# Hybrid block of gated recurrent attention and windowed pooling with final normalisation

A Trainium2 kernel in raw Bass, and a series of changes to it. Each change is traced through the code, then its result is given.

The kernel streams 88 weight blocks, and each float32 block is split by the scalar queue into a high part, in `w_hi` or for the last eight blocks in `wo0_hi` and `wo1_hi`, and by the vector queue into a remainder, in `w_lo` or in `wo0_lo` and `wo1_lo`; the tensor queue then runs three matmuls per pair of operands. Each of 216 projection units fills one of four `acc` banks, raises `acc_done`, and is copied out by scalar activations that raise `acc_read`. Between those units the tensor queue interleaves the attention of the previous head in the `misc`, `lev` and `small` banks, and `gated_o` on the vector queue writes that head's result to `a_hi` and `a_lo`, raising `a_done` twice a head. A mix loop, a pooling loop, a down projection with `merge` and an output projection with residual and row normalisation follow. All order between engines, and most order between dependent vector operations, comes from counting semaphores.

## The inputs

The reference program's inputs, by name, type and shape:

~~~text
x: float32 [1, 1024, 1024]
meta_tokens: float32 [16, 1024]
norm_w: float32 [1, 1024]
w_in: float32 [1, 1024, 8192]
b_in: float32 [1, 8192]
lb_logits: float32 [2, 1024]
hg_norm_w: float32 [1, 1024]
pool_w: float32 [1, 4, 256, 256]
pool_scale: float32 [1, 1024]
w_down_hg: float32 [1, 1024, 1024]
w_down_pool: float32 [1, 1024, 1024]
w_out: float32 [1, 1024, 1024]
final_norm_w: float32 [1024]
~~~

## The kernel

This version passes the check below. Parts that the changes do not touch are left out, as marked.

~~~python
from contextlib import ExitStack
import concourse.bass as bass
from concourse import mybir
ALU = mybir.AluOpType
ACT = mybir.ActivationFunctionType
AX = mybir.AxisListType
F32 = mybir.dt.float32
F32R = mybir.dt.float32r
U8 = mybir.dt.uint8
ds = bass.ds
P = 128
D = 1024
NK = D // P
SEQ = 1024
META = 16
L = META + SEQ
HEADS = 8
CHUNKS = SEQ // P
LEVELS = 7
HALF = 512
WINDOWS = (2, 4, 8, 16)
EPS = 1e-6
Q, F, V, G, U, PG, MH, MP = range(8)
WITH_META = ((0, 348), (348, 346), (694, 346))
NO_META = ((META, HALF), (META + HALF, HALF))
BLK_TAIL, BLK_MIX, BLK_POOL, BLK_DOWN, BLK_OUT, BLKS = 36, 40, 56, 72, 80, 88
U_TAIL, U_MIX, U_POOL, U_DOWN, U_OUT, UNITS = 88, 96, 128, 184, 200, 216
# ... lines 28 to 30 left out
def stream_order():
    order = []
    for j in range(HEADS):
        order += [("in", 8 * F + j), ("in", 8 * V + j), ("in", 8 * Q + j)]
        if j:
            order.append(("in", 8 * G + j - 1))
    order += [("in", 8 * MP + n) for n in range(4)] + [("in", 8 * G + HEADS - 1)]
    order += [("in", 8 * MP + n) for n in range(4, 8)]
    for n in range(8):
# ... lines 40 to 45 left out
    return order
def after(eng, sem, count):
    if not isinstance(count, int) or count > 0:
        eng.wait_ge(sem, count)
def first_unit(j):
    return 0 if isinstance(j, int) and j == 0 else j * 10 - 2
def first_block(j):
    return 0 if isinstance(j, int) and j == 0 else j * 4 - 1
class Steps:
    def __init__(self, eng, sem):
        self.eng, self.sem, self.base, self.n = eng, sem, 0, 0
    def mark(self, instruction):
        instruction.then_inc(self.sem, 1)
        self.n += 1
    def settle(self):
        self.eng.wait_ge(self.sem, self.base + self.n)
    def enter(self, i, i0, per):
        self.start = self.base + self.n
        self.base, self.n = (i - i0) * per + self.start, 0
    def leave(self, per, times):
        assert self.n == per, (self.n, per)
        self.base, self.n = self.start + per * times, 0
def hybrid_block(nc, x, meta, norm_w, wstream, pool_w, b_in, lb_logits, hg_norm_w, pool_scale, final_norm_w, out):
    names = ExitStack()
    with names:
        sem_names = [
# ... lines 72 to 75 left out
            "prepared", "v_tr", "v_copied", "level_mm", "level_done", "k_tr", "k_copied", "kv_mm",
            "state_done", "o_mm", "o_squared", "o_mean", "o_rstd", "o_normed", "o_tr", "a_done", "gate_done",
            "smp_stored0", "smp_stored1", "part_made", "part_stored0", "part_stored1",
            "pooled_done", "pgate_done", "pw_loaded", "pw_hi_done", "pw_lo_done", "c_done",
            "spill_loaded0", "spill_loaded1", "merged_done",
            "fnw_loaded", "xr_loaded0", "xr_loaded1", "z_done", "z_squared", "z_mean", "z_rstd",
            "row_done", "row_stored0", "row_stored1", "vec_step", "act_step",
        ]
        S = {n: names.enter_context(nc.semaphore(n)) for n in sem_names}
        here = [16512]
        def at(name, shape, dtype, offset=None):
            size = 4 if dtype != U8 else 1
            for n in shape[1:]:
                size *= n
            if offset is None:
                offset = here[0]
                here[0] += (size + 31) // 32 * 32
            return nc.alloc_sbuf_tensor_at(name, shape, dtype, offset=offset), offset
# ... lines 94 to 101 left out
        cur, _ = at("cur", [P, 3, 8], F32)
        lb, _ = at("lb", [P, HEADS], F32)
        one_minus_lb, _ = at("one_minus_lb", [P, HEADS], F32)
        hgw, _ = at("hgw", [P, HEADS], F32)
        psc, _ = at("psc", [P, NK], F32)
        logits, _ = at("logits", [P, 2, HEADS], F32)
        lexp, _ = at("lexp", [P, 2, HEADS], F32)
        lmax, _ = at("lmax", [P, HEADS], F32)
        x_ss, _ = at("x_ss", [P, 16], F32)
        x_ms, _ = at("x_ms", [P, 16], F32)
# ... lines 112 to 182 left out
        acc = [names.enter_context(nc.psum_tensor(f"acc{n}", [P, HALF], F32)) for n in range(4)]
        lev = names.enter_context(nc.psum_tensor("lev", [P, HALF], F32))
        misc = [names.enter_context(nc.psum_tensor(f"misc{n}", [P, HALF], F32)) for n in range(2)]
        small = names.enter_context(nc.psum_tensor("small", [P, HALF], F32))
        VM, KM, KVM = slice(128, 256), slice(256, 384), slice(384, 512)
        h_banks = ((misc[0], misc[1]), (lev, small))
        smp_dram = nc.dram_tensor("smp_spill", [NK, 2, P, HALF], F32, kind="Internal").ap()
        part_dram = nc.dram_tensor("part_spill", [NK, 2, P, HALF], F32, kind="Internal").ap()
# ... lines 191 to 197 left out
        def tile_of(i):
            return (META, 0) if i == 0 else (P, META + (i - 1) * P)
        def level_view(t, m, h):
            return t.rearrange("p (b h j) -> p b h j", h=2, j=1 << m)[:, :, h, :]
        def tree_at(m):
            if m == 0:
                return fg[:, :], META
            lo = sum(L >> n for n in range(1, min(m, 5))) + sum(SEQ >> n for n in range(5, m))
            with_meta = m <= 4
            n = (L if with_meta else SEQ) >> m
            return tree[:, lo:lo + n], (META >> m) if with_meta else 0
        block = names.enter_context(nc.Block())
        @block.sync
        def _(sp):
# ... lines 212 to 223 left out
            for t in range(CHUNKS):
                sp.wait_ge(S["row_done"], t + 1)
                sp.dma_start(out[t * P:(t + 1) * P, :], row[:, t % 2, :]).then_inc(row_stored[t % 2], 16)
            for s in range(2):
                sp.wait_ge(row_stored[s], 16 * (CHUNKS // 2))
        @block.gpsimd
        def _(pool):
# ... lines 231 to 257 left out
            def o_rstd(r):
                pool.wait_ge(S["o_mean"], r + 1)
                pool.tensor_tensor(o_rs[:, :], o_ms[:, :], minus_half[:, 0:CHUNKS], ALU.pow).then_inc(S["o_rstd"], 1)
            with pool.Fori(0, HEADS - 1) as r:
                o_rstd(r)
            def store_smp(n, u):
                for h in range(2):
                    pool.wait_ge(S["acc_read"], u + h + 1)
                    pool.dma_start(smp_dram[n, h], gm[:, h, :]).then_inc(smp_stored[h], 16)
            for n in range(4):
                store_smp(n, first_unit(HEADS) + 2 * n)
            o_rstd(HEADS - 1)
            for n in range(4, NK):
                store_smp(n, U_TAIL + 2 * (n - 4))
# ... lines 272 to 283 left out
            def load_spills(n, h):
                pool.dma_start(sp_in[:, h, :], smp_dram[n, h]).then_inc(spill_loaded[h], 16)
                pool.dma_start(pt_in[:, h, :], part_dram[n, h]).then_inc(spill_loaded[h], 16)
# ... lines 287 to 294 left out
            def residual(v):
                n, t = divmod(v, CHUNKS)
                after(pool, S["z_done"], v - 1)
                pool.dma_start(xr[:, v % 2, :], x[t * P:(t + 1) * P, n * HALF:(n + 1) * HALF]) \
                    .then_inc(xr_loaded[v % 2], 16)
            def z_rstd(t):
                pool.wait_ge(S["z_mean"], t + 1)
                pool.tensor_tensor(z_rs[:, t:t + 1], z_ms[:, t:t + 1], minus_half[:, 0:1], ALU.pow) \
                    .then_inc(S["z_rstd"], 1)
# ... lines 304 to 312 left out
        def _(act):
# ... lines 314 to 319 left out
            def split_hi(b, slot, free, dst=None, left=None):
                if left is not None:
                    act.wait_ge(S["acc_read"], left)
                act.wait_ge(raw_loaded[slot], b * 8 + (16 - 8 * slot))
                after(act, S["acc_done"], free)
                src = raw[:, slot, :] if dst is None else raw[:, slot, :].rearrange("p (k n) -> p k n", k=2)
                act.activation(w_hi[:, slot, :] if dst is None else dst, src, ACT.Copy).then_inc(S["w_hi_ready"], 1)
            def square_x(i):
                rows = tile_of(i)[0]
                act.wait_ge(x_loaded[i % 3], 16 * (i // 3 + 1))
                if i:
                    act.wait_ge(S["x_squared"], i)
                act.activation(xsq[0:rows, :], xin[0:rows, i % 3, :], ACT.Square,
                               accum_out=x_ss[0:rows, i:i + 1]).then_inc(S["x_squared"], 1)
            def h_high(i):
                rows, col = tile_of(i)
                act.wait_ge(S["h_tr"], i + 1)
                for q in range(2):
                    src = h_banks[i % 2][q][:, :].rearrange("p (k t) -> p k t", k=4)[:, :, 0:rows]
                    ins = act.activation(h_hi[:, 4 * q:4 * q + 4, col:col + rows], src, ACT.Copy)
                ins.then_inc(S["h_hi_done"], 1)
            act.wait_ge(S["lb_shifted"], 1)
            act.activation(lexp[:, :, :], lexp[:, :, :], ACT.Exp).then_inc(S["lb_exp"], 1)
            square_x(0)
            split_hi(0, 0, 0)
            square_x(1)
            h_high(0)
            square_x(2)
            h_high(1)
            split_hi(1, 1, 0)
            for i in range(3, CHUNKS + 1):
                square_x(i)
                h_high(i - 1)
            h_high(CHUNKS)
            act.wait_ge(S["params_loaded"], 64)
            def biases(n, before=None, negate=False):
                def copied(row, m, scale):
                    one = ds(m, 1) if not isinstance(m, int) else slice(m, m + 1)
                    steps.mark(act.activation(cur[:, row:row + 1, :], bias[:, one, :], ACT.Copy, scale=scale))
                copied(0, n, 1.0)
                if negate:
                    copied(1, n, -1.0)
                if before is not None:
                    copied(2, before, 1.0)
                steps.settle()
            def leave(u, bank, dst, n, func, part=None, row=0):
                act.wait_ge(S["acc_done"], u + 1)
                b = 0.0 if part is None else cur[:, row, part:part + 1]
                return act.activation(dst, acc[bank][:, 0:n], func, bias=b)
            def leave_f(u, k):
                c0, n = WITH_META[k]
                leave(u + k, BANKS10[k], fg[:, c0:c0 + n], n, ACT.Sigmoid, F)
                act.activation(sn[:, c0:c0 + n], acc[BANKS10[k]][:, 0:n], ACT.Sigmoid, bias=cur[:, 1, F:F + 1],
                               scale=-1.0).then_inc(S["acc_read"], 1)
            def leave_v(u, k, banks):
                c0, n = WITH_META[k]
                leave(u + 3 + k, banks[3 + k], vt[:, c0:c0 + n], n, ACT.Identity, V) \
                    .then_inc(S["acc_read"], 1)
            def leave_q(u, k, banks):
                leave(u + 6 + k, banks[6 + k], qr[:, k * HALF:(k + 1) * HALF], HALF, ACT.Identity, Q) \
                    .then_inc(S["acc_read"], 1)
            def leave_g(r, u, k):
                after(act, S["a_done"], r * 2)
                after(act, S["gate_done"], r * 2 + k)
                leave(u + 8 + k, BANKS10[8 + k], gt[:, k * HALF:(k + 1) * HALF], HALF, ACT.Identity, G, 2)
                act.activation(gs[:, :], acc[BANKS10[8 + k]][:, :], ACT.Sigmoid, bias=cur[:, 2, G:G + 1]) \
                    .then_inc(S["acc_read"], 1)
            def leave_gm(n, u, banks):
                act.wait_ge(S["acc_read"], u)
                biases(n, HEADS - 1)
                for h in range(2):
                    after(act, smp_stored[h], 16 * n)
                    leave(u + h, banks[h], gm[:, h, :], HALF, ACT.Sigmoid, MP) \
                        .then_inc(S["acc_read"], 1)
            def copy_v(r):
                act.wait_ge(S["v_tr"], r + 1)
                for q in range(2):
                    act.activation(vv[:, q * HALF:(q + 1) * HALF], misc[q][:, :], ACT.Copy)
                act.activation(vm[:, :], small[0:META, VM], ACT.Copy).then_inc(S["v_copied"], 1)
            def copy_k(r):
                act.wait_ge(S["k_tr"], r + 1)
                for q in range(2):
                    act.activation(ek[:, q * HALF:(q + 1) * HALF], misc[q][:, :], ACT.Copy)
                act.activation(km[:, :], small[0:META, KM], ACT.Copy).then_inc(S["k_copied"], 1)
            def square_o(r):
                act.wait_ge(S["o_mm"], r + 1)
                for q in range(2):
                    ins = act.activation(ek[:, q * HALF:(q + 1) * HALF], misc[q][:, :], ACT.Square)
                ins.then_inc(S["o_squared"], 1)
            biases(0, negate=True)
            for k in range(3):
                leave_f(0, k)
            split_hi(2, 0, 3)
            for k in range(3):
                leave_v(0, k, BANKS8)
            split_hi(3, 1, 6)
            for k in range(2):
                leave_q(0, k, BANKS8)
            def head_body(j):
                r, u, b = j - 1, first_unit(j), first_block(j)
                copy_v(r)
                split_hi(b + 1, 0, u, left=u)
                biases(j, r, negate=True)
                act.wait_ge(S["level_done"], r * LEVELS + 1)
                for k in range(3):
                    leave_f(u, k)
                split_hi(b + 2, 1, u + 3)
                for k in range(3):
                    leave_v(u, k, BANKS10)
                split_hi(b + 3, 0, u + 6)
                leave_q(u, 0, BANKS10)
                copy_k(r)
                leave_q(u, 1, BANKS10)
                split_hi(b + 4, 1, u + 8)
                leave_g(r, u, 0)
                square_o(r)
                leave_g(r, u, 1)
            head_body(1)
            with act.Fori(2, HEADS) as j:
                steps.enter(j, 2, 3)
                head_body(j)
            steps.leave(3, HEADS - 2)
            r, u, b = HEADS - 1, first_unit(HEADS), first_block(HEADS)
            copy_v(r)
            for n in range(4):
                split_hi(b + n + 1, (n + b + 1) % 2, u + 2 * n)
                if n < 3:
                    leave_gm(n, u + 2 * n, BANKS10[2 * n:])
            copy_k(r)
            leave_gm(3, u + 6, BANKS10[6:])
            split_hi(b + 5, 0, u + 8)
            leave_g(r, u, 0)
            square_o(r)
            leave_g(r, u, 1)
            for n in range(4):
                split_hi(BLK_TAIL + n + 1, (n + 1) % 2, U_TAIL + 2 * n)
                leave_gm(4 + n, U_TAIL + 2 * n, BANKS8[2 * n:])
            act.wait_ge(S["a_done"], 2 * HEADS)
            def mix_body(n, free):
                b, u = n * 2 + BLK_MIX, n * 4 + U_MIX
                split_hi(b + 1, 1, u, left=u)
                biases(n)
                for h in range(2):
                    after(act, S["part_made"], free + h)
                    leave(u + h, h, sm[:, h, :], HALF, ACT.Sigmoid, MH).then_inc(S["acc_read"], 1)
                split_hi(b + 2, 0, u + 2)
                for h in range(2):
                    leave(u + 2 + h, 2 + h, yb[:, h, :], HALF, ACT.Copy).then_inc(S["acc_read"], 1)
            mix_body(0, -1)
            with act.Fori(1, NK) as n:
                steps.enter(n, 1, 1)
                mix_body(n, n * 2 - 1)
            steps.leave(1, NK - 1)
            for h in range(2):
                act.wait_ge(part_stored[h], 16 * NK)
                act.wait_ge(smp_stored[h], 16 * NK)
            def pool_body(g):
                b, u = g * 4 + BLK_POOL, g * 14 + U_POOL
                split_hi(b + 1, 1, u, left=u)
                biases(g * 2, g * 2 + 1)
                after(act, S["pooled_done"], g * 2)
                for k in range(3):
                    c0, n = WITH_META[k]
                    leave(u + k, BANKS14[k], uu[:, 0, c0:c0 + n], n, ACT.Identity, U) \
                        .then_inc(S["acc_read"], 1)
                split_hi(b + 2, 0, u + 3)
                for k in range(3):
                    c0, n = WITH_META[k]
                    leave(u + 3 + k, BANKS14[3 + k], uu[:, 1, c0:c0 + n], n, ACT.Identity, U, 2) \
                        .then_inc(S["acc_read"], 1)
                split_hi(b + 3, 1, u + 6)
                act.wait_ge(S["pw_loaded"], g * 16 + 16)
                act.activation(pw_hi[:, :], pw[:, :], ACT.Copy).then_inc(S["pw_hi_done"], 1)
                after(act, S["c_done"], g * 4)
                for k in range(4):
                    if k == 2:
                        split_hi(b + 4, 0, u + 8)
                    row = 2 * (k // 2)
                    after(act, S["pgate_done"], g * 4 + k)
                    leave(u + 6 + k, BANKS14[6 + k], pg[:, k // 2, (k % 2) * HALF:(k % 2 + 1) * HALF], HALF,
                          ACT.Identity, PG, row)
                    act.activation(pgs[:, :], acc[BANKS14[6 + k]][:, :], ACT.Sigmoid, bias=cur[:, row, PG:PG + 1]) \
                        .then_inc(S["acc_read"], 1)
                for k in range(4):
                    after(act, S["c_done"], g * 4 + (k - 1))
                    leave(u + 10 + k, BANKS14[10 + k], mx[:, k % 2, :], HALF, ACT.Copy).then_inc(S["acc_read"], 1)
            pool_body(0)
# ... lines 507 to 511 left out
            def down_block(n, bank, split):
                split()
                for h in range(2):
                    after(act, S["merged_done"], n * 2 + (h - 1))
                    leave(n * 2 + (U_DOWN + h), bank + h, yp[:, h, :], HALF, ACT.Copy).then_inc(S["acc_read"], 1)
            down_block(0, 0, lambda: split_hi(BLK_DOWN + 1, 1, U_DOWN))
# ... lines 518 to 523 left out
            def split_out():
                for q in range(4):
                    split_hi(BLK_OUT + q, q % 2, 0, wo0_hi[:, 2 * q:2 * q + 2, :])
            down_block(NK - 1, 2, split_out)
            def square_z(v):
                n, t = divmod(v, CHUNKS)
                act.wait_ge(S["z_done"], v + 1)
                if v:
                    act.wait_ge(S["z_squared"], v)
                src = zz[:, t, :] if n == 0 else z1[:, t % 2, :]
                act.activation(zsq[:, :], src, ACT.Square, accum_out=z_ss[:, n, t:t + 1]).then_inc(S["z_squared"], 1)
# ... lines 535 to 537 left out
            for v in range(2 * CHUNKS):
                after(act, S["z_done"], v - 1)
                leave(U_OUT + v, v % 4, ob[:, v % 2, :], HALF, ACT.Copy).then_inc(S["acc_read"], 1)
                if v:
# ... lines 542 to 544 left out
        def _(pe):
            def three(out_ap, lhs, rhs, first, final):
                pairs = ((lhs[0], rhs[0]), (lhs[0], rhs[1]), (lhs[1], rhs[0]))
                for n, (a, b) in enumerate(pairs):
                    ins = pe.matmul(out_ap, a, b, start=first and n == 0, stop=final and n == 2)
                return ins
            def half_unit(u, bank, slot, rhs, cols, part):
                c0, n = cols
                if part == 0:
                    after(pe, S["acc_read"], u - 2)
                for k in range(4 * part, 4 * part + 4):
                    w = slice(k * P, (k + 1) * P)
                    ins = three(acc[bank][:, 0:n], (w_hi[:, slot, w], w_lo[:, slot, w]),
                                (rhs[0][:, k, c0:c0 + n], rhs[1][:, k, c0:c0 + n]), k == 0, k == NK - 1)
                if part == 1:
                    ins.then_inc(S["acc_done"], 1)
            def unit(u, bank, slot, rhs, cols):
                for part in range(2):
                    half_unit(u, bank, slot, rhs, cols, part)
            def weights(b):
                pe.wait_ge(S["w_lo_ready"], b + 1)
            def h_transposes(i):
                rows = tile_of(i)[0]
                pe.wait_ge(S["h_row"], i + 1)
                after(pe, S["h_lo_done"], i - 1)
                for k in range(NK):
                    o = (k % 4) * P
                    ins = pe.transpose(h_banks[i % 2][k // 4][:, o:o + rows], hrow[0:rows, i % 2, k * P:(k + 1) * P],
                                       ident[0:rows, 0:rows])
                ins.then_inc(S["h_tr"], 1)
            def v_transposes(r):
                pe.wait_ge(S["acc_read"], first_unit(r) + 6)
                after(pe, S["o_normed"], r)
                for c in range(CHUNKS):
                    pe.transpose(misc[c // 4][:, (c % 4) * P:(c % 4 + 1) * P],
                                 vt[:, META + c * P:META + (c + 1) * P], ident[:, :])
                pe.transpose(small[0:META, VM], vt[:, 0:META], ident[:, :]).then_inc(S["v_tr"], 1)
            def diagonal(r):
                pe.wait_ge(S["prepared"], r + 1)
                pe.wait_ge(S["v_copied"], r + 1)
                for c in range(CHUNKS):
                    pe.matmul(small[:, c:c + 1], ek[:, c * P:(c + 1) * P], ones[:, 0:1], start=True, stop=True)
            def level(r, m):
                if m:
                    pe.wait_ge(S["level_done"], r * LEVELS + m)
                for c in range(CHUNKS):
                    q = level_view(qt[:, c * P:(c + 1) * P], m, 1)
                    ins = pe.matmul(lev[:, c * 64:(c + 1) * 64], kt[:, META + c * P:META + (c + 1) * P], q,
                                    start=True, stop=True)
                ins.then_inc(S["level_mm"], 1)
            def k_transposes(r):
                pe.wait_ge(S["level_done"], r * LEVELS + LEVELS)
                after(pe, S["a_done"], r * 2)
                for c in range(CHUNKS):
                    pe.transpose(misc[c // 4][:, (c % 4) * P:(c % 4 + 1) * P],
                                 kt[:, META + c * P:META + (c + 1) * P], ident[:, :])
                pe.transpose(small[0:META, KM], kt[:, 0:META], ident[:, :]).then_inc(S["k_tr"], 1)
            def k_times_v(r):
                pe.wait_ge(S["k_copied"], r + 1)
                pe.matmul(small[:, KVM], km[:, :], vm[:, :], start=True, stop=True)
                for c in range(CHUNKS - 1):
                    s = slice(c * P, (c + 1) * P)
                    ins = pe.matmul(misc[c // 4][:, (c % 4) * P:(c % 4 + 1) * P], ek[:, s], vv[:, s],
                                    start=True, stop=True)
                ins.then_inc(S["kv_mm"], 1)
            def outputs(r):
                pe.wait_ge(S["state_done"], r + 1)
                for c in range(CHUNKS):
                    s = slice(c * P, (c + 1) * P)
                    dst = misc[c // 4][:, (c % 4) * P:(c % 4 + 1) * P]
                    pe.matmul(dst, qt[:, s], st[:, s], start=True, stop=False)
                    ins = pe.matmul(dst, att[:, s], vv[:, s], start=False, stop=True)
                ins.then_inc(S["o_mm"], 1)
            def o_transposes(r, v_next):
                pe.wait_ge(S["o_normed"], r + 1)
                if v_next:
                    pe.wait_ge(S["v_copied"], r + 2)
                for c in range(CHUNKS):
                    ins = pe.transpose(misc[c // 4][:, (c % 4) * P:(c % 4 + 1) * P], on[:, c * P:(c + 1) * P],
                                       ident[:, :])
                ins.then_inc(S["o_tr"], 1)
            def stage(pos, r, o_before):
                if pos == 0:
                    v_transposes(r)
                elif pos in (1, 3, 5, 7, 9, 11, 13):
                    if pos == 1:
                        diagonal(r)
                    level(r, pos // 2)
                elif pos == 2 and o_before:
                    o_transposes(r - 1, True)
                elif pos == 15:
                    k_transposes(r)
                elif pos == 16:
                    k_times_v(r)
                elif pos == 18:
                    outputs(r)
            hs, aa = (h_hi, h_lo), (a_hi, a_lo)
            head_blocks = ((0, WITH_META), (3, WITH_META), (6, NO_META), (8, NO_META))
            pe.wait_ge(S["consts_made"], 1)
            for blk, (u0, cols) in enumerate(head_blocks[:3]):
                for k, c in enumerate(cols):
                    if blk == 0:
                        for i in ((0, 1, 2, 3), (4, 5, 6), (7, 8))[k]:
                            h_transposes(i)
                        pe.wait_ge(S["h_lo_done"], (4, 7, 9)[k])
                    if k == 0:
                        weights(blk)
                    unit(u0 + k, BANKS8[u0 + k], blk % 2, hs, c)
            def head_body(j, o_before):
                u, b = first_unit(j), first_block(j)
                for blk, (u0, cols) in enumerate(head_blocks):
                    for k, c in enumerate(cols):
                        for part in range(2):
                            stage(2 * (u0 + k) + part, j - 1, o_before)
                            if k == 0 and part == 0:
                                weights(b + blk)
                            half_unit(u + (u0 + k), BANKS10[u0 + k], (blk + 1) % 2, hs, c, part)
            head_body(1, False)
            with pe.Fori(2, HEADS) as j:
                head_body(j, True)
            u, b = first_unit(HEADS), first_block(HEADS)
            for k in range(10):
                for part in range(2):
                    stage(2 * k + part, HEADS - 1, True)
                    if k % 2 == 0 and part == 0:
                        weights(b + k // 2)
                    half_unit(u + k, BANKS10[k], (k // 2 + 1) % 2, hs, NO_META[k % 2], part)
            for k in range(8):
                if k % 2 == 0:
                    weights(BLK_TAIL + k // 2)
                unit(U_TAIL + k, BANKS8[k], (k // 2) % 2, hs, NO_META[k % 2])
                if k == 0:
                    o_transposes(HEADS - 1, False)
            pe.wait_ge(S["a_done"], 2 * HEADS)
            with pe.Fori(0, NK) as n:
                weights(n * 2 + BLK_MIX)
                for h in range(2):
                    unit(n * 4 + (U_MIX + h), h, 0, hs, NO_META[h])
                weights(n * 2 + (BLK_MIX + 1))
                for h in range(2):
                    unit(n * 4 + (U_MIX + 2 + h), 2 + h, 1, aa, (h * HALF, HALF))
            with pe.Fori(0, 4) as g:
                u, b = g * 14 + U_POOL, g * 4 + BLK_POOL
                for blk, (u0, cols) in enumerate(((0, WITH_META), (3, WITH_META), (6, NO_META), (8, NO_META))):
                    weights(b + blk)
                    for k, c in enumerate(cols):
                        unit(u + (u0 + k), BANKS14[u0 + k], blk % 2, hs, c)
                pe.wait_ge(S["pooled_done"], g * 2 + 2)
                pe.wait_ge(S["pw_lo_done"], g + 1)
                for k in range(4):
                    o, c0 = k // 2, (k % 2) * HALF
                    pe.wait_ge(S["acc_read"], u + (8 + k))
                    for i in range(2):
                        w = slice(i * 256 + o * P, i * 256 + (o + 1) * P)
                        ins = three(acc[BANKS14[10 + k]][:, :], (pw_hi[:, w], pw_lo[:, w]),
                                    (p_hi[:, i, c0:c0 + HALF], p_lo[:, i, c0:c0 + HALF]), i == 0, i == 1)
                    ins.then_inc(S["acc_done"], 1)
            pe.wait_ge(S["c_done"], 16)
            with pe.Fori(0, NK // 2) as i:
                for s in range(2):
                    weights(i * 2 + (BLK_DOWN + s))
                    for h in range(2):
                        unit(i * 4 + (U_DOWN + 2 * s + h), 2 * s + h, s, aa, (h * HALF, HALF))
            pe.wait_ge(S["merged_done"], 2 * NK)
            for n, wo in enumerate(((wo0_hi, wo0_lo), (wo1_hi, wo1_lo))):
                weights(BLK_OUT + 4 * n + 3)
                for t in range(CHUNKS):
                    v = n * CHUNKS + t
                    pe.wait_ge(S["acc_read"], U_OUT + v - 2)
                    s = slice(META + t * P, META + (t + 1) * P)
                    for k in range(NK):
                        ins = three(acc[v % 4][:, :], (h_hi[:, k, s], h_lo[:, k, s]), (wo[0][:, k, :], wo[1][:, k, :]),
                                    k == 0, k == NK - 1)
                    ins.then_inc(S["acc_done"], 1)
        @block.vector
        def _(dve):
# ... lines 721 to 728 left out
            def x_mean(i):
                rows = tile_of(i)[0]
                dve.wait_ge(S["x_squared"], i + 1)
                dve.tensor_scalar(x_ms[0:rows, i:i + 1], x_ss[0:rows, i:i + 1], 1.0 / D, EPS, ALU.mult, ALU.add) \
                    .then_inc(S["x_mean"], 1)
            def h_row(i):
                rows = tile_of(i)[0]
                dve.wait_ge(S["x_rstd"], i + 1)
                after(dve, S["h_tr"], i - 1)
                dve.scalar_tensor_tensor(hrow[0:rows, i % 2, :], xin[0:rows, i % 3, :], x_rs[0:rows, i:i + 1],
                                         nw[0:rows, :], ALU.mult, ALU.mult).then_inc(S["h_row"], 1)
            def h_low(i):
                rows, col = tile_of(i)
                dve.wait_ge(S["h_hi_done"], i + 1)
                for q in range(2):
                    src = h_banks[i % 2][q][:, :].rearrange("p (k t) -> p k t", k=4)[:, :, 0:rows]
                    ks, ts = slice(4 * q, 4 * q + 4), slice(col, col + rows)
                    ins = dve.tensor_tensor(h_lo[:, ks, ts], src, h_hi[:, ks, ts].bitcast(F32), ALU.subtract)
                ins.then_inc(S["h_lo_done"], 1)
            def split_lo(b, slot, dst=None, hi=None):
                dve.wait_ge(S["w_hi_ready"], b + 1)
                src = raw[:, slot, :]
                if dst is None:
                    dst, hi = w_lo[:, slot, :], w_hi[:, slot, :]
                else:
                    src = src.rearrange("p (k n) -> p k n", k=2)
                dve.tensor_tensor(dst, src, hi.bitcast(F32), ALU.subtract).then_inc(S["w_lo_ready"], 1)
# ... lines 756 to 778 left out
            def prepare(r):
                dve.wait_ge(S["acc_read"], first_unit(r) + 8)
                one = ds(r, 1)
                steps.mark(dve.tensor_scalar(kt[:, :], sn[:, :], one_minus_lb[:, one], None, ALU.mult))
                steps.mark(dve.tensor_scalar(fg[:, :], fg[:, :], one_minus_lb[:, one], lb[:, one], ALU.mult, ALU.add))
                steps.settle()
                steps.mark(dve.tensor_tensor(ek[:, :], qr[:, :], kt[:, META:L], ALU.mult))
                dve.tensor_tensor(qt[:, :], qr[:, :], fg[:, META:L], ALU.mult).then_inc(S["prepared"], 1)
            def diagonal():
                data = small[:, 0:CHUNKS].rearrange("p (c o) -> p c o", o=1).to_broadcast([P, CHUNKS, P])
                keep = dmask[:, :].rearrange("p (o t) -> p o t", o=1).to_broadcast([P, CHUNKS, P])
                steps.mark(dve.copy_predicated(att[:, :].rearrange("p (c t) -> p c t", t=P), keep, data))
# ... lines 791 to 836 left out
            def gate(r, u, k):
                dve.wait_ge(S["acc_read"], u + (9 + k))
                g = gt[:, k * HALF:(k + 1) * HALF]
                dve.scalar_tensor_tensor(g, g, hgw[:, ds(r, 1)], gs[:, :], ALU.mult, ALU.mult) \
                    .then_inc(S["gate_done"], 1)
            def gated_o(r):
                dve.wait_ge(S["gate_done"], r * 2 + 2)
                dve.wait_ge(S["o_tr"], r + 1)
                for q in range(2):
# ... lines 846 to 848 left out
                    pr = prod[:, :].rearrange("p (o t) -> p o t", o=1)
                    after(dve, S["a_done"], r * 2 + q)
                    dve.tensor_tensor(a_hi[:, ds(r, 1), s], o, g, ALU.mult)
                    steps.mark(dve.tensor_tensor(pr, o, g, ALU.mult))
                    steps.settle()
                    dve.tensor_tensor(a_lo[:, ds(r, 1), s], pr, a_hi[:, ds(r, 1), s].bitcast(F32), ALU.subtract) \
                        .then_inc(S["a_done"], 1)
            split_lo(2, 0)
            split_lo(3, 1)
# ... lines 858 to 877 left out
            PER_HEAD = 3 + 1 + 2 * LEVELS + (CHUNKS - 1) + 1 + 2
            head_body(1, False)
            with dve.Fori(2, HEADS) as j:
                steps.enter(j, 2, PER_HEAD)
                head_body(j, True)
            steps.leave(PER_HEAD, HEADS - 2)
            r, u, b = HEADS - 1, first_unit(HEADS), first_block(HEADS)
            prepare(r)
            split_lo(b + 1, 0)
# ... lines 887 to 906 left out
            def mix_body(n, stored):
                b, u = n * 2 + BLK_MIX, n * 4 + U_MIX
                split_lo(b + 1, 1)
                split_lo(b + 2, 0)
                for h in range(2):
                    dve.wait_ge(S["acc_read"], u + (3 + h))
                    after(dve, part_stored[h], stored)
                    dve.tensor_tensor(part[:, h, :], sm[:, h, :], yb[:, h, :], ALU.mult).then_inc(S["part_made"], 1)
            mix_body(0, 0)
            with dve.Fori(1, NK) as n:
                mix_body(n, n * 16)
            def pooled(g, k, u):
                w, src = WINDOWS[g], uu[:, k, :]
                dve.wait_ge(S["acc_read"], u + 3 * (k + 1))
                after(dve, S["pooled_done"], 2 * g + k)
                after(dve, S["c_done"], 4 * g)
                bufs, s = [pool_a, pool_b], src
                for n in range(w.bit_length() - 1):
# ... lines 925 to 936 left out
            def pool_gate(g, k, u):
                dve.wait_ge(S["acc_read"], u + 7 + k)
                v = pg[:, k // 2, (k % 2) * HALF:(k % 2 + 1) * HALF]
                n = 2 * g + k // 2
                dve.scalar_tensor_tensor(v, v, psc[:, n:n + 1], pgs[:, :], ALU.mult, ALU.mult) \
                    .then_inc(S["pgate_done"], 1)
            for g in range(4):
# ... lines 944 to 958 left out
                for k in range(4):
                    n, s = 2 * g + k // 2, slice((k % 2) * HALF, (k % 2 + 1) * HALF)
                    dve.wait_ge(S["acc_read"], u + 11 + k)
                    after(dve, S["c_done"], 4 * g + k)
                    dve.wait_ge(S["pooled_done"], 2 * g + 2)
                    tmp = pool_a[:, 0:HALF]
# ... lines 965 to 967 left out
                    dve.tensor_tensor(a_lo[:, n, s], tmp, a_hi[:, n, s].bitcast(F32), ALU.subtract) \
                        .then_inc(S["c_done"], 1)
            def merge(n, h):
                dve.wait_ge(S["acc_read"], n * 2 + (U_DOWN + h + 1))
                dve.wait_ge(spill_loaded[h], n * 32 + 32)
                s = slice(META + h * HALF, META + (h + 1) * HALF)
                one, hh = ds(n, 1), slice(h, h + 1)
                steps.mark(dve.tensor_tensor(mg[:, hh, :], yp[:, hh, :], sp_in[:, hh, :], ALU.mult))
                steps.settle()
                dve.tensor_tensor(h_hi[:, one, s], mg[:, hh, :], pt_in[:, hh, :], ALU.add)
                steps.mark(dve.tensor_tensor(mg[:, hh, :], mg[:, hh, :], pt_in[:, hh, :], ALU.add))
                steps.settle()
                dve.tensor_tensor(h_lo[:, one, s], mg[:, hh, :], h_hi[:, one, s].bitcast(F32), ALU.subtract) \
                    .then_inc(S["merged_done"], 1)
            PER_PAIR = 8
            with dve.Fori(0, NK // 2 - 1) as i:
                steps.enter(i, 0, PER_PAIR)
                for s in range(2):
                    split_lo(i * 2 + (BLK_DOWN + s + 1), 1 - s)
                    for h in range(2):
                        merge(i * 2 + s, h)
            steps.leave(PER_PAIR, NK // 2 - 1)
            split_lo(BLK_OUT - 1, 1)
            for h in range(2):
                merge(NK - 2, h)
            for q in range(4):
                ks = slice(2 * q, 2 * q + 2)
                split_lo(BLK_OUT + q, q % 2, wo0_lo[:, ks, :], wo0_hi[:, ks, :])
            for h in range(2):
                merge(NK - 1, h)
            for q in range(4):
                ks = slice(2 * q, 2 * q + 2)
                split_lo(BLK_OUT + 4 + q, q % 2, wo1_lo[:, ks, :], wo1_hi[:, ks, :])
            def z_of(v):
                n, t = divmod(v, CHUNKS)
                return zz[:, t, :] if n == 0 else z1[:, t % 2, :]
            def add_residual(v):
                dve.wait_ge(S["acc_read"], U_OUT + v + 1)
                dve.wait_ge(xr_loaded[v % 2], 16 * (v // 2 + 1))
                after(dve, S["row_done"], v - CHUNKS - 1)
                dve.tensor_tensor(z_of(v), ob[:, v % 2, :], xr[:, v % 2, :], ALU.add).then_inc(S["z_done"], 1)
            def finish_rows(t):
                dve.wait_ge(S["z_squared"], CHUNKS + t + 1)
                one = slice(t, t + 1)
                steps.mark(dve.tensor_tensor(z_ms[:, one], z_ss[:, 0, one], z_ss[:, 1, one], ALU.add))
                steps.settle()
                dve.tensor_scalar(z_ms[:, one], z_ms[:, one], 1.0 / D, EPS, ALU.mult, ALU.add) \
                    .then_inc(S["z_mean"], 1)
                dve.wait_ge(S["z_rstd"], t + 1)
                after(dve, row_stored[t % 2], 16 * (t // 2))
                for n in range(2):
                    s = slice(n * HALF, (n + 1) * HALF)
                    ins = dve.scalar_tensor_tensor(row[:, t % 2, s], z_of(n * CHUNKS + t), z_rs[:, one], fnw[:, s],
                                                   ALU.mult, ALU.mult)
                ins.then_inc(S["row_done"], 1)
            for v in range(CHUNKS + 1):
                add_residual(v)
            dve.wait_ge(S["fnw_loaded"], 16)
            for v in range(CHUNKS + 1, 2 * CHUNKS):
                finish = v - CHUNKS - 1
                add_residual(v)
                finish_rows(finish)
            finish_rows(CHUNKS - 1)
def kernel(**inputs):
    import numpy as np
    import concourse.bacc as bacc
    from concourse.bass_utils import run_bass_kernel_spmd
    def blocks(w):
        r, c = w.shape
        return w.reshape(r // P, P, c // P, P).transpose(2, 1, 0, 3).reshape(c // P, P, r)
    mats = {"in": blocks(inputs["w_in"][0]), "down_hg": blocks(inputs["w_down_hg"][0]),
            "down_pool": blocks(inputs["w_down_pool"][0])}
    mats["out"] = inputs["w_out"][0].reshape(4, 2, P, 2, HALF).transpose(3, 0, 2, 1, 4).reshape(8, P, D)
    arrays = {
        "x": inputs["x"][0],
        "meta": inputs["meta_tokens"],
        "norm_w": inputs["norm_w"],
        "wstream": np.stack([mats[m][n] for m, n in stream_order()]),
        "pool_w": inputs["pool_w"][0].reshape(4, 2, P, 256).transpose(0, 2, 1, 3).reshape(4, P, 512),
        "b_in": inputs["b_in"][0].reshape(8, 8, P).transpose(2, 1, 0),
        "lb_logits": inputs["lb_logits"].reshape(2, HEADS, P).transpose(2, 0, 1),
        "hg_norm_w": inputs["hg_norm_w"][0].reshape(HEADS, P).T,
        "pool_scale": inputs["pool_scale"][0].reshape(NK, P).T,
        "final_norm_w": inputs["final_norm_w"].reshape(1, D),
# ... lines 1052 to 1054 left out
    for name, a in arrays.items():
        a = np.ascontiguousarray(a)
        fed[f"in_{name}"] = a
        args[name] = nc.dram_tensor(f"in_{name}", a.shape, mybir.dt.from_np(a.dtype), kind="ExternalInput").ap()
    args["out"] = nc.dram_tensor("out_z", (SEQ, D), F32, kind="ExternalOutput").ap()
# ... lines 1060 to 1063 left out
~~~

## The check

Each version is built for the chip and then run in the instruction-level simulator with its race detector on. The run must end, and the outputs must be finite and agree with the reference within bounds. A version can fail by a data race (a PSUM bank conflict among them), a semaphore race, a deadlock, NaN or inf, wrong values, a read of memory that it has not written, or a refusal by the build. The simulator fills memory that was never written with NaN and refuses most reads of bytes that still belong to an earlier tile.

## Change 1, to the kernel above

~~~diff
--- before.py
+++ after.py
@@ -675,7 +675,7 @@
                 unit(U_TAIL + k, BANKS8[k], (k // 2) % 2, hs, NO_META[k % 2])
                 if k == 0:
                     o_transposes(HEADS - 1, False)
-            pe.wait_ge(S["a_done"], 2 * HEADS)
+            pe.wait_ge(S["a_done"], HEADS)
             with pe.Fori(0, NK) as n:
                 weights(n * 2 + BLK_MIX)
                 for h in range(2):
~~~

The change lowers the count of `a_done` that the tensor queue awaits before its mix loop from `2 * HEADS` to `HEADS`. Two things are to be checked: whether every matmul that reads `a_hi` and `a_lo` starts after `gated_o(HEADS - 1)` has written them, and whether the first `BLK_MIX` units, on `h_hi` and `h_lo`, write `acc[0]` and `acc[1]` only after their earlier readers finish.

The matmuls on `aa` stand behind `weights(n * 2 + (BLK_MIX + 1))`. With `BLK_MIX` at 40 the first trip awaits `w_lo_ready` 42, which `split_lo(41, 1)` raises after `w_hi_ready` 42. The scalar queue splits blocks 0 to 40 before `mix_body(0, -1)`, so increment 42 comes from its `split_hi(b + 1, 1, u, left=u)`. That is issued past the scalar queue's own `act.wait_ge(S["a_done"], 2 * HEADS)`, which still asks for 16. `gated_o` raises `a_done` twice a head, so 16 is the last `a_lo` write of head 7. The chain puts every matmul on `aa` behind it.

The first mix units are 96 and 97, and `after(pe, S["acc_read"], u - 2)` asks 94 and 95 of them. All readers of `acc` are scalar activations; the last one of each unit raises `acc_read`, and none raises `a_done`. `gated_o(7)` awaits `gate_done` 16, whose `gate` asks `acc_read` 88, and `o_tr` 8, raised just behind unit 88. So 16 never vouched for the counts 94 and 95, and the unchanged `acc_read` line guards these banks, exactly as in the kernel given as passing.

Verdict: it passes the check.

Result: the version passed the check.

## Change 2, to the kernel above

~~~diff
--- before.py
+++ after.py
@@ -379,7 +379,7 @@
                 leave(u + 6 + k, banks[6 + k], qr[:, k * HALF:(k + 1) * HALF], HALF, ACT.Identity, Q) \
                     .then_inc(S["acc_read"], 1)
             def leave_g(r, u, k):
-                after(act, S["a_done"], r * 2)
+                after(act, S["a_done"], r)
                 after(act, S["gate_done"], r * 2 + k)
                 leave(u + 8 + k, BANKS10[8 + k], gt[:, k * HALF:(k + 1) * HALF], HALF, ACT.Identity, G, 2)
                 act.activation(gs[:, :], acc[BANKS10[8 + k]][:, :], ACT.Sigmoid, bias=cur[:, 2, G:G + 1]) \
@@ -454,7 +454,7 @@
             for n in range(4):
                 split_hi(BLK_TAIL + n + 1, (n + 1) % 2, U_TAIL + 2 * n)
                 leave_gm(4 + n, U_TAIL + 2 * n, BANKS8[2 * n:])
-            act.wait_ge(S["a_done"], 2 * HEADS)
+            act.wait_ge(S["a_done"], HEADS)
             def mix_body(n, free):
                 b, u = n * 2 + BLK_MIX, n * 4 + U_MIX
                 split_hi(b + 1, 1, u, left=u)
~~~

The change halves two `a_done` counts awaited on the scalar queue, from `r * 2` to `r` in `leave_g` and from `2 * HEADS` to `HEADS` before `mix_body(0, -1)`. Two things are to be checked: whether `leave_g(r, u, k)` overwrites `gt` only after `gated_o(r - 1)` has read it, and whether `mix_body` writes `sm` and `yb` only after `gated_o(HEADS - 1)` is done with any bytes they share.

`gated_o(r - 1)` brings `a_done` to `2r` when it is done with `gt`. In `head_body` and in the last head, the scalar queue runs `copy_k(r)` before either `leave_g` call, and `copy_k` begins with `act.wait_ge(S["k_tr"], r + 1)`. That count comes from the last transpose of `k_transposes(r)`, which the tensor queue starts only past `after(pe, S["a_done"], r * 2)`. For `r = 1` the new line asks 1, yet `k_tr` 2 already implies `a_done` 2. The overwrite of `gt` follows the reads for every head.

In `mix_body(0, -1)` `u` is 96, so `leave` awaits `acc_done` 97 and 98 before writing `sm`, then 99 and 100 before `yb`. Units 0 to 95 supply 96 increments; number 97 belongs to unit 96, issued past `pe.wait_ge(S["a_done"], 2 * HEADS)` on the tensor queue. The Trainium skill's TensorE page states that matmuls complete in program order. `a_done` 16 is raised by the last instruction of `gated_o(7)`, so these writes follow all of it, whichever bytes they share.

Verdict: it passes the check.

Result: the version passed the check.

## Change 3, to the kernel above

~~~diff
--- before.py
+++ after.py
@@ -454,7 +454,7 @@
             for n in range(4):
                 split_hi(BLK_TAIL + n + 1, (n + 1) % 2, U_TAIL + 2 * n)
                 leave_gm(4 + n, U_TAIL + 2 * n, BANKS8[2 * n:])
-            act.wait_ge(S["a_done"], 2 * HEADS)
+            act.wait_ge(S["a_done"], HEADS)
             def mix_body(n, free):
                 b, u = n * 2 + BLK_MIX, n * 4 + U_MIX
                 split_hi(b + 1, 1, u, left=u)
~~~

The change lowers the count of `a_done` that the scalar queue awaits before `mix_body(0, -1)` from `2 * HEADS` to `HEADS`. Two things are to be checked: whether the first `split_hi` of `mix_body` writes `w_hi` only after the matmuls on that slot finish, and whether the writes of `sm` and `yb` follow the last access by `gated_o(HEADS - 1)` to any bytes they share.

The first call is `split_hi(b + 1, 1, u, left=u)` with `b` at 40 and `u` at 96. Slot 1 last held block 39: in the tail `(k // 2) % 2` is 1 for `k` of 6 and 7, which are units 94 and 95. `split_hi` awaits `acc_read` 96 and `acc_done` 96. Each unit raises `acc_done` once, on its last matmul, and matmuls complete in program order by the Trainium skill's TensorE page, so 96 covers units 0 to 95. The vector read of block 39 in `w_hi` precedes unit 94 through `weights`, which awaited `w_lo_ready` 40. The slot is free, and `a_done` has no part in that.

The writes of `sm` come from `leave(u + h, h, sm[:, h, :], HALF, ACT.Sigmoid, MH)`, which awaits `acc_done` 97 and 98; those of `yb` await 99 and 100. Increment 97 is unit 96, and the tensor queue issues it only past `pe.wait_ge(S["a_done"], 2 * HEADS)`. Sixteen is two increments for each of eight heads, the last on the closing `a_lo` write of `gated_o(7)`. Both buffers are written after that function has ended.

Verdict: it passes the check.

Result: the version passed the check.
